# A change to a kernel

A Trainium2 kernel in raw Bass. Each change is traced through the code before it is run; then its result is given, and at the end why.

## The inputs

From the reference program:

~~~python
D_MODEL = 1024
BATCH = 1
SEQ = 1024
DEPTH = 1
D_MIX = D_MODEL
GLA_HEADS = 4
GLA_DV = D_MIX // 2 // GLA_HEADS
GLA_DK = GLA_DV // 2
GLA_RANK = 16
GLA_GATE_TAU = 16.0
GLA_CHUNK = 64
SWA_HEADS = 8
SWA_KV_HEADS = 2
SWA_HEAD_DIM = D_MIX // 2 // SWA_HEADS
SWA_WINDOW = 128
N_EXPERTS = 32
TOP_K = 4
D_FF = D_MODEL
SWIGLU_LIMIT = 7.0
SWIGLU_ALPHA = 1.702
MOE_BLOCK = 128
NORM_EPS = 1e-5
SPLIT_SIZES = (
    GLA_HEADS * GLA_DK,
    GLA_HEADS * GLA_DK,
    GLA_HEADS * GLA_DV,
    GLA_HEADS * GLA_DV,
    GLA_RANK,
    SWA_HEADS * SWA_HEAD_DIM,
    SWA_KV_HEADS * SWA_HEAD_DIM,
    SWA_KV_HEADS * SWA_HEAD_DIM,
)
D_IN = sum(SPLIT_SIZES)
D_CAT = GLA_HEADS * GLA_DV + SWA_HEADS * SWA_HEAD_DIM
kernel_name = "hymba_gla_swa_sink_moe"
_drawn_inputs = setup_inputs
def setup_inputs(seed: int = 0) -> dict:
    key = jax.random.key(seed)
    ks = jax.random.split(key, 20)
    f32 = jnp.float32
    def nrm(k, shape, scale):
        return jax.random.normal(k, shape, f32) * scale
    Ly = DEPTH
    return {
        "x": nrm(ks[0], (BATCH, SEQ, D_MODEL), 1.0),
        "norm1_g": 1.0 + nrm(ks[1], (Ly, D_MODEL), 0.02),
        "w_in": nrm(ks[2], (Ly, D_MODEL, D_IN), D_MODEL ** -0.5),
        "w_alpha_up": nrm(ks[3], (Ly, GLA_RANK, GLA_HEADS * GLA_DK), GLA_RANK ** -0.5),
        "b_alpha": nrm(ks[4], (Ly, GLA_HEADS * GLA_DK), 0.1) + 2.0,
        "gla_norm_g": 1.0 + nrm(ks[5], (Ly, GLA_DV), 0.02),
        "swa_sinks": nrm(ks[6], (Ly, SWA_HEADS), 0.5),
        "swa_norm_g": 1.0 + nrm(ks[7], (Ly, SWA_HEAD_DIM), 0.02),
        "w_out": nrm(ks[8], (Ly, D_CAT, D_MODEL), D_CAT ** -0.5),
        "norm2_g": 1.0 + nrm(ks[9], (Ly, D_MODEL), 0.02),
        "w_router": nrm(ks[10], (Ly, D_MODEL, N_EXPERTS), D_MODEL ** -0.5),
        "b_router": nrm(ks[11], (Ly, N_EXPERTS), 0.01),
        "w_glu": nrm(ks[12], (Ly, N_EXPERTS, D_MODEL, D_FF), D_MODEL ** -0.5),
        "b_glu": nrm(ks[13], (Ly, N_EXPERTS, D_FF), 0.01),
        "w_lin": nrm(ks[14], (Ly, N_EXPERTS, D_MODEL, D_FF), D_MODEL ** -0.5),
        "b_lin": nrm(ks[15], (Ly, N_EXPERTS, D_FF), 0.01),
        "w_down": nrm(ks[16], (Ly, N_EXPERTS, D_FF, D_MODEL), D_FF ** -0.5),
        "b_down": nrm(ks[17], (Ly, N_EXPERTS, D_MODEL), 0.01),
        "final_g": 1.0 + nrm(ks[18], (D_MODEL,), 0.02),
    }
def setup_inputs(seed=0):
    import zlib
    import numpy as np
    out = dict(_drawn_inputs(seed))
    spreads = {}
    factors = {'swa_sinks': 8.0, 'b_glu': 8.0, 'b_lin': 22.288, 'b_down': 8.0, 'final_g': 8.439}
    for name, (base, spread) in spreads.items():
        noise = np.random.default_rng([zlib.crc32(name.encode()), seed]).standard_normal(out[name].shape)
        drawn = base * np.exp(spread * noise) if base else spread * noise
        out[name] = __import__('jax').numpy.asarray(drawn.astype(out[name].dtype))
    for name, factor in factors.items():
        out[name] = (out[name] * factor).astype(out[name].dtype)
    return out
~~~

## The kernel

This version passes the check below. Parts that the changes do not touch are left out, as marked.

~~~python
from contextlib import ExitStack
import concourse.bass as bass
from concourse import mybir
F32, F32R = mybir.dt.float32, mybir.dt.float32r
I32, U32 = mybir.dt.int32, mybir.dt.uint32
ALU, ACT = mybir.AluOpType, mybir.ActivationFunctionType
AX_X = mybir.AxisListType.X
P = 128
SEQ, D = 1024, 1024
TILES = SEQ // P
KT = D // P
EPS = 1e-5
GLA_HEADS, GLA_DK, GLA_DV, RANK, CHUNK, TAU = 4, 64, 128, 16, 64, 16.0
PAIRS = GLA_HEADS // 2
CHUNKS = SEQ // CHUNK
SWA_HEADS, KV_HEADS, DH, WINDOW = 8, 2, 64, 128
# ... lines 17 to 25 left out
EXPERTS, TOP_K, DFF, LIMIT, ALPHA = 32, 4, 1024, 7.0, 1.702
GROUP_ROWS = 2 * P
MAX_GROUPS = (TOP_K * SEQ + EXPERTS * (GROUP_ROWS - 1)) // GROUP_ROWS
GROUPS = MAX_GROUPS + 1
BLOCKS = 2 * GROUPS
SPARE = TOP_K * SEQ
def project(nc, x, norm1_g, w_in, ident, qaT, kaT, va, ra, qbT, kbT, vbz):
    HALF = KT // 2
    SLOTS = 4
    units = [
# ... lines 36 to 41 left out
    with ExitStack() as ctx:
        def sb(name, shape, dt=F32):
            return ctx.enter_context(nc.sbuf_tensor(name, shape, dt))
        def sem(name):
            return ctx.enter_context(nc.semaphore(name))
        uTh, uTl = sb("uTh", [P, KT, SEQ], F32R), sb("uTl", [P, KT, SEQ], F32R)
        raw = sb("w_in_raw", [P, SLOTS, HALF, 256])
        wh, wl = sb("w_in_hi", [P, SLOTS, HALF, 256], F32R), sb("w_in_lo", [P, SLOTS, HALF, 256], F32R)
# ... lines 50 to 57 left out
        g1_loaded, eps_set, w_loaded = sem("g1_loaded"), sem("eps1_set"), [sem(f"w_in_loaded{i}") for i in range(SLOTS)]
        summed, rooted, inverted, normed = sem("x_summed"), sem("x_rooted"), sem("x_inverted"), sem("x_normed_s")
        uT_turned, uT_hi, uT_lo = sem("uT_turned"), sem("uT_hi"), sem("uT_lo")
        w_hi, w_lo, unit_done = sem("w_in_hi_s"), sem("w_in_lo_s"), sem("unit_done")
# ... lines 62 to 77 left out
        with nc.Block() as block:
# ... lines 79 to 104 left out
            def _(act):
# ... lines 106 to 117 left out
                def split(h):
                    act.wait_ge(w_loaded[h % SLOTS], arrived(h))
                    if h >= SLOTS:
                        act.wait_ge(unit_done, (h - SLOTS) // 2 + 1)
                    n = width(h // 2)
                    nc.scalar.activation(wh[:, h % SLOTS, :, 0:n], raw[:, h % SLOTS, :, 0:n], ACT.Copy).then_inc(w_hi, 1)
# ... lines 124 to 134 left out
            def _(dve):
# ... lines 136 to 151 left out
                def split(h):
                    dve.wait_ge(w_hi, h + 1)
                    n = width(h // 2)
                    nc.vector.tensor_tensor(wl[:, h % SLOTS, :, 0:n], raw[:, h % SLOTS, :, 0:n],
                                            wh[:, h % SLOTS, :, 0:n].bitcast(F32), ALU.subtract).then_inc(w_lo, 1)
# ... lines 157 to 167 left out
            def _(pe):
# ... lines 169 to 178 left out
                for n, (u, c, at, _, wide) in enumerate(outs):
# ... lines 180 to 185 left out
                    for k in range(KT):
                        slot, kk = (2 * u + k // HALF) % SLOTS, k % HALF
# ... lines 188 to 200 left out
def gla(nc, w_alpha_up, b_alpha, ident, qaT, kaT, va, vbz, cat):
    with ExitStack() as ctx:
        def sb(name, shape, dt=F32):
            return ctx.enter_context(nc.sbuf_tensor(name, shape, dt))
        def sem(name):
            return ctx.enter_context(nc.semaphore(name))
        zT = sb("zT", [RANK, SEQ])
        w_up, b_up = sb("w_alpha", [RANK, PAIRS * P]), sb("b_alpha", [P, PAIRS])
        soft, gate, cum = (sb(n, [P, PAIRS, SEQ]) for n in ("softplus", "log_gate", "log_gate_sum"))
# ... lines 210 to 391 left out
def swa(nc, swa_sinks, ident, qbT, kbT, vbz, cat):
    units = [(n, g) for n in range(TILES) for g in range(KV_HEADS)]
    with ExitStack() as ctx:
        def sb(name, shape, dt=F32):
            return ctx.enter_context(nc.sbuf_tensor(name, shape, dt))
        def sem(name):
            return ctx.enter_context(nc.semaphore(name))
# ... lines 399 to 538 left out
def mix_out(nc, x, w_out, gla_norm_g, swa_norm_g, norm2_g, w_router, b_router, ident, ra, cat, logits, h_rows, hn_rows):
    GG = GLA_HEADS + SWA_HEADS
    with ExitStack() as ctx:
        def sb(name, shape, dt=F32):
            return ctx.enter_context(nc.sbuf_tensor(name, shape, dt))
        def sem(name):
            return ctx.enter_context(nc.semaphore(name))
        raw = sb("w_out_raw", [P, 2, D])
        wh, wl = sb("w_out_hi", [P, KT, D], F32R), sb("w_out_lo", [P, KT, D], F32R)
# ... lines 548 to 562 left out
        w_loaded, w_hi, w_lo = [sem(f"w_out_loaded{i}") for i in range(2)], sem("w_out_hi_s"), sem("w_out_lo_s")
# ... lines 564 to 573 left out
        with nc.Block() as block:
# ... lines 575 to 604 left out
            def _(act):
# ... lines 606 to 610 left out
                for k in range(KT):
                    act.wait_ge(w_loaded[k % 2], 16 * (k // 2 + 1))
                    nc.scalar.activation(wh[:, k, :], raw[:, k % 2, :], ACT.Copy).then_inc(w_hi, 1)
# ... lines 614 to 622 left out
                def turn(t):
                    for half in range(2):
# ... lines 625 to 627 left out
                        nc.scalar.activation(cTh[:, half * 4:half * 4 + 4, :], ps_t[half][:].rearrange("p (k n) -> p k n", k=4),
                                             ACT.Copy).then_inc(t_hi, 1)
                root(0)
                turn(0)
                for t in range(TILES):
# ... lines 633 to 641 left out
                    nc.scalar.activation(rms2[:, t:t + 1], ss2[:, t:t + 1], ACT.Sqrt, bias=eps[:], scale=1.0 / D).then_inc(h_rooted, 1)
                    for half in range(2):
# ... lines 644 to 648 left out
                        nc.scalar.activation(hnT[:, half * 4:half * 4 + 4, :], ps_t[half][:].rearrange("p (k n) -> p k n", k=4),
                                             ACT.Copy).then_inc(hnT_done, 1)
            @block.vector
            def _(dve):
                nc.vector.memset(eps[:], EPS).then_inc(eps_set, 1)
                dve.wait_ge(gains_loaded, 16 * GG)
                for k in range(KT):
                    dve.wait_ge(w_hi, k + 1)
                    nc.vector.tensor_tensor(wl[:, k, :], raw[:, k % 2, :], wh[:, k, :].bitcast(F32), ALU.subtract).then_inc(w_lo, 1)
                def norm(t):
# ... lines 659 to 662 left out
                    nc.vector.reduce_sum(ss[:, GLA_HEADS:GG], sq[:, 512:D].rearrange("p (h v) -> p h v", v=DH), AX_X).then_inc(grouped, 1)
# ... lines 664 to 670 left out
                    nc.vector.tensor_tensor(a, a, rstd[:, 0:GLA_HEADS].unsqueeze(2).to_broadcast([P, GLA_HEADS, GLA_DV]), ALU.mult).then_inc(scaled, 1)
                    nc.vector.tensor_tensor(b, b, rstd[:, GLA_HEADS:GG].unsqueeze(2).to_broadcast([P, SWA_HEADS, DH]), ALU.mult).then_inc(scaled, 1)
# ... lines 673 to 677 left out
                def turn(t):
                    for half in range(2):
                        dve.wait_ge(t_hi, 2 * t + half + 1)
                        nc.vector.tensor_tensor(cTl[:, half * 4:half * 4 + 4, :], ps_t[half][:].rearrange("p (k n) -> p k n", k=4),
                                                cTh[:, half * 4:half * 4 + 4, :].bitcast(F32), ALU.subtract).then_inc(t_lo, 1)
# ... lines 683 to 686 left out
                for t in range(TILES):
# ... lines 688 to 703 left out
                    nc.vector.tensor_tensor(logits[:, t, :], ps_l[:, 0:EXPERTS], b_r[:], ALU.add).then_inc(logit_done, 1)
            @block.tensor
            def _(pe):
# ... lines 707 to 718 left out
                for t in range(TILES):
# ... lines 720 to 722 left out
                    for k in range(KT):
                        if t == 0:
                            pe.wait_ge(w_lo, k + 1)
# ... lines 726 to 735 left out
                    for half in range(2):
                        if t + 1 < TILES:
                            pe.wait_ge(t_lo, 2 * (t + 1) + half + 1)
                        for k in range(4):
                            c = (half * 4 + k) * P
                            last = nc.tensor.transpose(ps_t[half][:, k * P:(k + 1) * P], hn[:, c:c + P], ident[:])
                        last.then_inc(hn_turned, 1)
                    pe.wait_ge(hnT_done, 2 * t + 2)
                    if t:
                        pe.wait_ge(logit_done, t)
                    for k in range(KT):
                        mm = nc.tensor.matmul(ps_l[:, 0:EXPERTS], hnT[:, k, :], w_r[:, k, :], start=(k == 0), stop=(k == KT - 1))
                    mm.then_inc(logit_ready, 1)
def dispatch(nc, logits, gate, token_of, pair_of, group_expert, group_second, last_group):
    E, T = EXPERTS, TILES
    with ExitStack() as ctx:
        def sb(name, shape, dt=F32):
            return ctx.enter_context(nc.sbuf_tensor(name, shape, dt))
        def sem(name):
            return ctx.enter_context(nc.semaphore(name))
        best, where, where_f = sb("best", [P, T, 8]), sb("where", [P, T, 8], U32), sb("where_f", [P, T, 8])
# ... lines 757 to 763 left out
        before = sb("tiles_before", [P, T + 1, E])
# ... lines 765 to 772 left out
        ps_c = ctx.enter_context(nc.psum_tensor("count_ps", [P, 512], F32))
        ps_tok = ctx.enter_context(nc.psum_tensor("token_ps", [P, 512], F32))
        step, made, made0 = sem("dve_step"), sem("consts_made"), sem("ones_made")
        masked, prefixed = sem("routed_s"), sem("prefixed")
        gates_in, gates_exp = sem("gates_in"), sem("gates_exp")
        hot_ready, hot_used, tokens_ready = sem("hot_ready"), sem("hot_used"), sem("tokens_ready")
        with nc.Block() as block:
            @block.gpsimd
            def _(pool):
                nc.gpsimd.memset(ones[:], 1.0).then_inc(made0, 1)
                pool.wait_ge(made0, 1)
                nc.gpsimd.affine_select(out=below[:], in_=ones[:], compare_op=ALU.is_gt, fill=0.0, base=0,
                                        pattern=[[1, P]], channel_multiplier=-1).then_inc(made, 1)
                pairs_plus_1, spare_plus_1 = pair_iota[:], spare_iota[:]
                for ap, pattern, mult in ((e_iota[:], [[0, T], [1, E]], 0), (row_iota[:], [[1, P]], 0), (pairs_plus_1, [[1, TOP_K], [TOP_K * P, T]], TOP_K),
                                          (g_iota[:], [[1, GROUPS], [0, E]], 0), (spare_plus_1, [[0, GROUPS], [P, 2]], 1)):
                    base = 1 if ap is pairs_plus_1 else SPARE + 1 if ap is spare_plus_1 else 0
                    nc.gpsimd.iota(ap, pattern=pattern, base=base, channel_multiplier=mult, allow_small_or_imprecise_dtypes=True).then_inc(made, 1)
# ... lines 791 to 795 left out
            def _(dve):
                count = [0]
                def then(ins):
                    count[0] += 1
                    ins.then_inc(step, 1)
                    dve.wait_ge(step, count[0])
                v = nc.vector
                for t in range(T):
                    v.max(best[:, t, :], logits[:, t, :]).then_inc(step, 1)
                count[0] += T
                dve.wait_ge(step, count[0])
                for t in range(T):
                    v.max_index(where[:, t, :], best[:, t, :], logits[:, t, :]).then_inc(step, 1)
                count[0] += T
                dve.wait_ge(step, count[0])
                v.tensor_tensor(shifted[:], best[:, :, 0:TOP_K], best[:, :, 0:1].to_broadcast([P, T, TOP_K]), ALU.subtract).then_inc(gates_in, 1)
                then(v.tensor_copy(where_f[:], where[:]))
                dve.wait_ge(made, 6)
                for k in range(TOP_K):
                    v.tensor_tensor(hot[:, k], e_iota[:], where_f[:, :, k:k + 1].to_broadcast([P, T, E]), ALU.is_equal).then_inc(step, 1)
                count[0] += TOP_K
                dve.wait_ge(step, count[0])
# ... lines 818 to 839 left out
                for k in range(TOP_K):
                    v.tensor_tensor(tmp[:, k], hot[:, k], place[:], ALU.mult).then_inc(step, 1)
                count[0] += TOP_K
                dve.wait_ge(step, count[0])
# ... lines 844 to 878 left out
            def _(pe):
                pe.wait_ge(masked, 1)
                pe.wait_ge(made, 1)
                rows = mask[:].rearrange("p t e -> p (t e)")
                nc.tensor.matmul(ps_p[:, 0:T * E], below[:], rows, start=True, stop=True).then_inc(prefixed, 1)
                nc.tensor.matmul(ps_c[:, 0:T * E], ones[:], rows, start=True, stop=True).then_inc(prefixed, 1)
                for n in range(TOP_K * T):
                    pe.wait_ge(hot_ready, 2 * n + 2)
                    mm = nc.tensor.matmul(ps_tok[:, 0:BLOCKS], J[:, n % 4, :], R[:, n % 4, :], start=(n == 0), stop=(n == TOP_K * T - 1))
# ... lines 888 to 904 stand in the diff
        hTh, hTl = sb("hidT_hi", [P, 2, KT, P], F32R), sb("hidT_lo", [P, 2, KT, P], F32R)
        glu, sig, lin = sb("glu", [P, 2, DFF]), sb("glu_sigmoid", [P, 2, 512]), sb("lin", [P, 2, 512])
        hid = sb("hidden", [P, 2, DFF])
        y = sb("y", [P, 2, D])
# ... lines 909 to 930 stand in the diff
            return eng.value_load(last_group[0:1, 0:1], min_val=TOP_K * SEQ // GROUP_ROWS - 1, max_val=MAX_GROUPS - 1) + 1
        def expert_at(eng, s):
            return eng.value_load(group_expert[0:1, bass.ds(s, 1)], min_val=0, max_val=EXPERTS - 1)
# ... lines 934 to 1010 stand in the diff
                        act.wait_ge(swished, 2 * s + c)
                    nc.scalar.activation(sig[:, 0:nb], glu[:, 0:nb, c * 512:c * 512 + 512], ACT.Sigmoid, scale=ALPHA).then_inc(sig_done, 1)
                def piece(n, to, j, q):
# ... lines 1014 to 1031 stand in the diff
                    P0 = 4 if first else 8 * s
# ... lines 1033 to 1039 stand in the diff
                            if i in (2, 3):
                                piece(P0 + i - 2, hTh, 0, i - 2)
                            if i in (4, 5):
                                pieces2(P0 + i - 2, hTh, second_last, i - 4)
                            if i in (8, 9):
                                piece(P0 + i - 4, xTh, 0, i - 8)
                            if i in (10, 11):
                                pieces2(P0 + i - 4, xTh, second_next, i - 10)
# ... lines 1048 to 1054 stand in the diff
                        for q in (0, 1):
                            pieces2(P0 + 2 + q, xTh, second_next, q)
# ... lines 1057 to 1059 left out
                second = second_at(act, 0)
                for q in (0, 1):
# ... lines 1062 to 1080 stand in the diff
            @block.vector
# ... lines 1082 to 1104 stand in the diff
                    g = glu[:, 0:nb, c * 512:c * 512 + 512]
# ... lines 1106 to 1112 stand in the diff
                def swish(s, c, nb):
                    g = glu[:, 0:nb, c * 512:c * 512 + 512]
                    dve.wait_ge(sig_done, 2 * s + c + 1)
                    v.tensor_tensor(g, g, sig[:, 0:nb], ALU.mult).then_inc(swished, 1)
                def take_lin(s, c, bank, nb, done, units):
                    dve.wait_ge(half_done, done)
                    if not isinstance(s, int) or c:
                        dve.wait_ge(hid_done, 2 * s + c)
                    v.tensor_tensor(lin[:, 0:nb], ps_u[bank][:, 0:nb], rows_of(bias_l, c, nb), ALU.add).then_inc(unit_taken, 1)
                    dve.wait_ge(unit_taken, units + 1)
# ... lines 1123 to 1125 left out
                    v.scalar_tensor_tensor(out=hid[:, 0:nb, c * 512:c * 512 + 512], in0=lin[:, 0:nb], scalar=1.0,
                                           in1=glu[:, 0:nb, c * 512:c * 512 + 512], op0=ALU.add, op1=ALU.mult).then_inc(hid_done, 1)
# ... lines 1128 to 1138 stand in the diff
                    P0 = 4 if first else 8 * s
                    def bank(n):
                        return n % BANKS if first else unit_bank(n)
                    def evacuate(i):
                        if i in (2, 4):
                            for_blocks(dve, second, lambda nb: take_glu(s, i // 2 - 1, bank(i // 2 - 1), nb, base + i, 4 * s + i // 2 - 1))
# ... lines 1145 to 1150 left out
                    for i in range(UP if first else TURN):
                        if not first:
                            if i in (2, 3):
                                piece(P0 + i - 2, hTh, hTl, 0, i - 2)
                            if i in (4, 5):
                                pieces2(P0 + i - 2, hTh, hTl, second_last, i - 4)
                            if i in (8, 9):
                                piece(P0 + i - 4, xTh, xTl, 0, i - 8)
# ... lines 1159 to 1165 stand in the diff
                        for q in (0, 1):
                            pieces2(P0 + 2 + q, xTh, xTl, second_next, q)
                    evacuate(UP if first else TURN)
                second = second_at(dve, 0)
                for q in (0, 1):
# ... lines 1171 to 1178 stand in the diff
                last = second_at(dve, count - 1)
                for q in (0, 1):
# ... lines 1181 to 1187 stand in the diff
            def _(pe):
                count = groups_of(pe)
                def piece(n, of, j, q, guard=True):
                    if guard:
                        pe.wait_ge(piece_lo, n - 1)
                    for k in range(4):
                        c = (4 * q + k) * P
# ... lines 1195 to 1205 stand in the diff
                            k = 4 * k_half + kk
                            out = ps_u[bank][:, j]
                            nc.tensor.matmul(out, stat_hi[:, j, k, :], wh[:, slot, kk, :], start=(k == 0), stop=False)
                            nc.tensor.matmul(out, stat_hi[:, j, k, :], wl[:, slot, kk, :], start=False, stop=False)
# ... lines 1210 to 1216 stand in the diff
                    P0 = 4 if first else 8 * s
                    for i in range(UP if first else TURN):
                        if not first:
# ... lines 1220 to 1225 left out
                            if i == 8:
                                for j in (0, 1):
                                    pe.wait_ge(rows_loaded[j], 16 * (s + 2))
# ... lines 1229 to 1234 left out
                        if i % 2 == 0:
                            if unit >= 3:
                                pe.wait_ge(unit_taken, 4 * s + unit - 2)
                            elif not first:
# ... lines 1239 to 1241 left out
                                    pe.wait_ge(y_done, 2 * s + unit - 2)
                        if i == 0:
# ... lines 1244 to 1250 stand in the diff
                        for j in (0, 1):
                            pe.wait_ge(rows_loaded[j], 32)
                        for q in (0, 1):
                            piece(P0 + q, rows, 0, q)
                        for q in (0, 1):
                            pieces2(P0 + 2 + q, rows, second_next, q)
                second = second_at(pe, 0)
                for j in (0, 1):
                    pe.wait_ge(rows_loaded[j], 16)
# ... lines 1260 to 1273 left out
                for i in range(TURN - UP):
                    if i == 0:
# ... lines 1276 to 1282 stand in the diff
        def sb(name, shape, dt=F32):
            return ctx.enter_context(nc.sbuf_tensor(name, shape, dt))
        def sem(name):
            return ctx.enter_context(nc.semaphore(name))
# ... lines 1287 to 1296 left out
        with nc.Block() as block:
            @block.sync
            def _(sp):
                sp.dma_start(gf[:], final_g.partition_broadcast(P)).then_inc(g_loaded, 16)
                for t in range(TILES + 1):
                    if t < TILES:
                        if t >= BUFS:
                            sp.wait_ge(normed, t - BUFS + 1)
                        sp.dma_start(yt[:, t % BUFS], y_t[t]).then_inc(y_loaded[t % BUFS], 16)
                        sp.dma_start(ht[:, t % BUFS], h_t[t]).then_inc(h_loaded[t % BUFS], 16)
                    if t:
                        sp.wait_ge(normed, t)
                        sp.dma_start(o_t[t - 1], ot[:, (t - 1) % 2]).then_inc(stored[(t - 1) % 2], 16)
                for i in (0, 1):
                    sp.wait_ge(stored[i], 16 * (TILES // 2))
# ... lines 1312 to 1332 left out
            def _(act):
                act.wait_ge(eps_set, 1)
                for t in range(TILES):
# ... lines 1336 to 1338 left out
                    nc.scalar.activation(rms[:, t:t + 1], ss[:, t:t + 1], ACT.Sqrt, bias=eps[:], scale=1.0 / D).then_inc(rooted, 1)
def make_ident(nc, ctx):
    ident = ctx.enter_context(nc.sbuf_tensor("ident", [P, P], F32))
    zeroed, done = (ctx.enter_context(nc.semaphore(n)) for n in ("ident_zeroed", "ident_done"))
    with nc.Block() as block:
        @block.gpsimd
        def _(pool):
            nc.gpsimd.memset(ident[:], 0.0).then_inc(zeroed, 1)
            pool.wait_ge(zeroed, 1)
            nc.gpsimd.affine_select(out=ident[:], in_=ident[:], compare_op=ALU.not_equal, fill=1.0, base=0,
                                    pattern=[[-1, P]], channel_multiplier=1).then_inc(done, 1)
            pool.wait_ge(done, 1)
    return ident
# ... lines 1352 to 1357 stand in the diff
        ident = make_ident(nc, whole)
        logits, gate = keep("logits", [P, TILES, EXPERTS]), keep("gate", [P, TILES, TOP_K])
        token_of, pair_of = keep("token_of", [P, BLOCKS], U32), keep("pair_of", [P, BLOCKS], U32)
        group_expert, group_second, last_group = keep("group_expert", [1, GROUPS], I32), keep("group_second", [1, GROUPS], I32), keep("last_group", [1, 1], I32)
        with ExitStack() as mixer:
            def sb(name, shape, dt=F32):
                return mixer.enter_context(nc.sbuf_tensor(name, shape, dt))
            ra = sb("ra", [P, TILES, 512])
            with ExitStack() as attention:
                def at(name, shape):
                    return attention.enter_context(nc.sbuf_tensor(name, shape, F32, side="right"))
                qaT, kaT, va = at("qaT", [P, PAIRS, SEQ]), at("kaT", [P, PAIRS, SEQ]), at("va", [P, TILES, 512])
                qbT, kbT, vbz = at("qbT", [P, 4, SEQ]), at("kbT", [P, 1, SEQ]), at("vbz", [P, TILES, VZ])
                project(nc, x[0], norm1_g[0], w_in[0], ident, qaT, kaT, va, ra, qbT, kbT, vbz)
                cat = sb("cat", [P, TILES, D])
                gla(nc, w_alpha_up[0], b_alpha[0], ident, qaT, kaT, va, vbz, cat)
                swa(nc, swa_sinks[0], ident, qbT, kbT, vbz, cat)
# ... lines 1375 to 1381 stand in the diff
def kernel(**inputs):
    import numpy as np
# ... lines 1384 to 1395 left out
~~~

## The check

Each version is built for the chip and then run in the instruction-level simulator with its race detector on. The run must end, and the outputs must be finite and agree with the reference within bounds. A version can fail by a data race, a semaphore race, a deadlock, NaN or inf, wrong values, a read of memory that it has not written, or a refusal by the build. The simulator fills memory that was never written with NaN and refuses most reads of bytes that still belong to an earlier tile.

## Change 1, to the kernel above

~~~diff
--- before.py
+++ after.py
@@ -888,17 +888,18 @@
                     mm.then_inc(hot_used, 1)
                 pe.wait_ge(hot_used, TOP_K * T)
                 pe.sem_inc(tokens_ready, 1)
-def experts(nc, hn_rows, w_glu, b_glu, w_lin, b_lin, w_down, b_down, ident, token_of, group_expert, group_second, last_group, pair_of, y_rows):
-    SLOTS = 4
+def experts(nc, hn_rows, w_glu, b_glu, w_lin, b_lin, w_down, b_down, ident, token_of, group_expert, group_second, last_group, pair_of, y_rows, unused):
+    RAW, SLOTS = 6, 4
     LEAD = SLOTS - 1
     UP, TURN = 8, 12
+    POOL_HALVES = (7, 11)
     BANKS = 3
     with ExitStack() as ctx:
         def sb(name, shape, dt=F32):
             return ctx.enter_context(nc.sbuf_tensor(name, shape, dt))
         def sem(name):
             return ctx.enter_context(nc.semaphore(name))
-        raw = sb("w_raw", [P, SLOTS, 4, 512])
+        raw = sb("w_raw", [P, RAW, 4, 512])
         wh, wl = sb("w_hi", [P, SLOTS, 4, 512], F32R), sb("w_lo", [P, SLOTS, 4, 512], F32R)
         rows = sb("group_rows", [P, 2, D])
         xTh, xTl = sb("xT_hi", [P, 2, KT, P], F32R), sb("xT_lo", [P, 2, KT, P], F32R)
@@ -909,22 +910,36 @@
         bias_g, bias_l, bias_d = sb("glu_bias", [P, DFF]), sb("lin_bias", [P, DFF]), sb("down_bias", [P, D])
         ps_t = [ctx.enter_context(nc.psum_tensor(f"piece_ps{i}", [P, 512], F32)) for i in range(2)]
         ps_u = [ctx.enter_context(nc.psum_tensor(f"unit_ps{i}", [P, 2, 512], F32)) for i in range(BANKS)]
-        w_loaded = [sem(f"w_loaded{i}") for i in range(SLOTS)]
-        w_hi, w_lo, half_done = sem("w_hi_s"), sem("w_lo_s"), sem("half_done")
+        w_loaded = [sem(f"w_loaded{i}") for i in range(RAW)]
+        w_hi, w_lo, w_lo_pool, half_done = sem("w_hi_s"), sem("w_lo_s"), sem("w_lo_pool_s"), sem("half_done")
+        up_spread, down_spread, zeroed = sem("up_bias_spread"), sem("down_bias_spread"), sem("y_zeroed")
         unit_taken = sem("unit_taken")
         rows_loaded = [sem(f"rows_loaded{i}") for i in range(2)]
         turned, piece_hi, piece_lo = sem("piece_turned"), sem("piece_hi"), sem("piece_lo")
         up_bias_loaded, down_bias_loaded = sem("up_bias_loaded"), sem("down_bias_loaded")
         clipped, sig_done, swished = sem("glu_clipped"), sem("glu_sig_done"), sem("glu_swished")
         lin_clipped, hid_done = sem("lin_clipped"), sem("hid_done")
-        act_ended, gather_begun = sem("act_ended"), sem("gather_begun")
+        act_ended, pool_waited = sem("act_ended"), sem("pool_waited")
         y_done, y_stored = sem("y_done"), sem("y_stored")
         y_free = sem("y_free")
         mats = [m.rearrange("e (k p) n -> e p k n", p=P) for m in (w_glu, w_lin, w_down)]
         def halves_before(s):
             return TURN * s - (TURN - UP)
-        def units_before(s):
-            return 6 * s - 2
+        def in_turn(n, first):
+            return n + TURN - UP if first else n
+        def raw_slot(n, first):
+            return (in_turn(n, first) + 2) % RAW
+        def loads_to(n, s, first):
+            return n // RAW + 1 if first else 2 * s - 1 + (n + 8) // RAW
+        def by_pool(n, first):
+            return in_turn(n, first) % TURN in POOL_HALVES
+        def wait_lo(eng, n, s, first):
+            m = in_turn(n, first)
+            pool_done = m // TURN * 2 + sum(m % TURN >= h for h in POOL_HALVES)
+            if by_pool(n, first):
+                eng.wait_ge(w_lo_pool, pool_done if first else 2 * s + pool_done)
+            else:
+                eng.wait_ge(w_lo, m - pool_done + 1 - (4 if first else 0) if first else 10 * s - 4 + m - pool_done + 1)
         def unit_bank(n):
             return (n - 2) % BANKS
         def groups_of(eng):
@@ -934,77 +949,117 @@
         def second_at(eng, s):
             return eng.value_load(group_second[0:1, bass.ds(s, 1)], min_val=0, max_val=1)
         def for_blocks(eng, second, emit):
-            with eng.If(second == 1):
+            with eng.If(second == 0):
+                emit(1)
+            with eng.Else():
                 emit(2)
-            with eng.Else():
-                emit(1)
         with nc.Block() as block:
             @block.sync
             def _(sp):
                 count = groups_of(sp)
-                def load(matrix, expert, column_half, k_half, slot, before):
-                    if before is not None:
-                        sp.wait_ge(w_lo, before)
+                def load(n, s, first, matrix, expert):
+                    slot, column_half, k_half = raw_slot(n, first), n // 2 % 2, n % 2
+                    if not first or n >= RAW:
+                        wait_lo(sp, n - RAW, s, first)
                     sp.dma_start(raw[:, slot], mats[matrix][bass.ds(expert, 1), :, k_half * 4:k_half * 4 + 4, column_half * 512:column_half * 512 + 512]
                                  .rearrange("e p k n -> p (e k) n")).then_inc(w_loaded[slot], 16)
-                def load_up(s, base):
+                def load_up(s, first):
                     expert = expert_at(sp, s)
-                    for i in range(UP):
-                        free = base + i - SLOTS + 1
-                        load(i // 4, expert, i // 2 % 2, i % 2, i % SLOTS, free if not isinstance(free, int) or free > 0 else None)
-                def load_down(s, base):
-                    expert = expert_at(sp, s)
-                    for i in range(TURN - UP):
-                        load(2, expert, i // 2, i % 2, i % SLOTS, base + i - SLOTS + 1)
-                load_up(0, 0)
+                    for n in range(UP):
+                        load(n, s, first, n // 4, expert)
+                load_up(0, True)
                 with sp.Fori(1, count) as s:
-                    load_up(s, halves_before(s))
-                    load_down(s - 1, halves_before(s) + UP)
-                load_down(count - 1, halves_before(count))
+                    load_up(s, False)
+                    expert = expert_at(sp, s - 1)
+                    for n in range(UP, TURN):
+                        load(n, s, False, 2, expert)
+                expert = expert_at(sp, count - 1)
+                for n in range(TURN - UP):
+                    load(n, count, False, 2, expert)
             @block.gpsimd
             def _(pool):
                 count = groups_of(pool)
+                indices, index_ready = sb("row_tokens", [P, 2], U32), sem("index_ready")
+                places, place_ready = sb("row_pairs", [P, 2], U32), sem("place_ready")
                 def gather(s):
+                    second = second_at(pool, s)
+                    nc.gpsimd.tensor_copy(indices[:], token_of[:, bass.ds(s * 2, 2)]).then_inc(index_ready, 1)
+                    pool.wait_ge(index_ready, s + 1)
+                    pool.sem_inc(pool_waited, 1)
                     def fetch(j):
                         pool.indirect_dma_start(rows[:, j, :], None, hn_rows, bass.IndirectOffsetOnAxis(ap=indices[:, j:j + 1], axis=0)
                                                 ).then_inc(rows_loaded[j], 16)
-                    nc.gpsimd.tensor_copy(indices[:], token_of[:, bass.ds(s * 2, 2)]).then_inc(index_ready, 1)
-                    pool.wait_ge(index_ready, s + 1)
-                    pool.sem_inc(gather_begun, 1)
                     fetch(0)
-                    fetch(1)
+                    with pool.If(second == 0):
+                        pool.dma_start(rows[0:1, 1, :], hn_rows[0:1, :]).then_inc(rows_loaded[1], 16)
+                    with pool.Else():
+                        fetch(1)
                 def store(s):
+                    second = second_at(pool, s)
                     nc.gpsimd.tensor_copy(places[:], pair_of[:, bass.ds(s * 2, 2)]).then_inc(place_ready, 1)
                     pool.wait_ge(place_ready, s + 1)
                     pool.wait_ge(y_done, 2 * s + 4)
-                    pool.sem_inc(gather_begun, 1)
-                    for j in (0, 1):
+                    pool.sem_inc(pool_waited, 1)
+                    def send(j):
                         pool.indirect_dma_start(y_rows, bass.IndirectOffsetOnAxis(ap=places[:, j:j + 1], axis=0), y[:, j, :], None
                                                 ).then_inc(y_stored, 16)
-                    pool.wait_ge(y_stored, 32 * (s + 1))
-                    pool.sem_inc(y_free, 1)
-                places, place_ready, y_zeroed = sb("row_pairs", [P, 2], U32), sem("place_ready"), sem("y_zeroed")
-                nc.gpsimd.memset(y[:], 0.0).then_inc(y_zeroed, 1)
-                pool.wait_ge(y_zeroed, 1)
-                indices, index_ready = sb("row_tokens", [P, 2], U32), sem("index_ready")
-                pool.sem_inc(y_free, 1)
+                    send(0)
+                    with pool.If(second == 0):
+                        pool.dma_start(unused, y[0:1, 1, :]).then_inc(y_stored, 16)
+                    with pool.Else():
+                        send(1)
+                def split(n, s, first):
+                    base = 0 if first else halves_before(s)
+                    pool.wait_ge(w_hi, base + n + 1)
+                    if not first or n >= SLOTS:
+                        pool.wait_ge(half_done, base + n - SLOTS + 1)
+                    nc.gpsimd.tensor_tensor(wl[:, n % SLOTS], raw[:, raw_slot(n, first)], wh[:, n % SLOTS].bitcast(F32), ALU.subtract
+                                            ).then_inc(w_lo_pool, 1)
+                def spread_up(s):
+                    pool.wait_ge(up_bias_loaded, 32 * (s + 1))
+                    pool.sem_inc(pool_waited, 1)
+                    nc.gpsimd.partition_broadcast(bias_g[:], bias_g[0:1, :]).then_inc(up_spread, 1)
+                    nc.gpsimd.partition_broadcast(bias_l[:], bias_l[0:1, :]).then_inc(up_spread, 1)
+                def spread_down(s):
+                    pool.wait_ge(down_bias_loaded, 16 * (s + 1))
+                    pool.sem_inc(pool_waited, 1)
+                    nc.gpsimd.partition_broadcast(bias_d[:], bias_d[0:1, :]).then_inc(down_spread, 1)
+                nc.gpsimd.memset(y[:], 0.0).then_inc(zeroed, 1)
+                pool.wait_ge(zeroed, 1)
+                for j in (0, 1):
+                    pool.dma_start(unused, y[0:1, 1, :]).then_inc(y_stored, 16)
                 gather(0)
+                spread_up(0)
+                split(POOL_HALVES[0] - TURN + UP, 0, True)
                 pool.wait_ge(turned, 4)
                 gather(1)
+                split(POOL_HALVES[1] - TURN + UP, 0, True)
+                spread_up(1)
                 with pool.Fori(1, count) as s:
                     pool.wait_ge(turned, 8 * s)
                     gather(s + 1)
+                    spread_down(s - 1)
+                    split(POOL_HALVES[0], s, False)
+                    pool.wait_ge(y_stored, 32 * s)
+                    pool.sem_inc(y_free, 1)
+                    split(POOL_HALVES[1], s, False)
+                    spread_up(s + 1)
                     store(s - 1)
+                spread_down(count - 1)
+                pool.wait_ge(y_stored, 32 * count)
+                pool.sem_inc(y_free, 1)
                 store(count - 1)
+                pool.wait_ge(y_stored, 32 * (count + 1))
             @block.scalar
             def _(act):
                 count = groups_of(act)
-                def split(n, base, offset):
-                    slot = n % SLOTS
-                    act.wait_ge(w_loaded[slot], (base // SLOTS if isinstance(base, int) else offset) * 16 + 16 * (n // SLOTS + 1))
-                    if not isinstance(base, int) or base + n >= SLOTS:
-                        act.wait_ge(half_done, base + n - SLOTS + 1)
-                    nc.scalar.activation(wh[:, slot], raw[:, slot], ACT.Copy).then_inc(w_hi, 1)
+                def split(n, s, first):
+                    act.wait_ge(w_loaded[raw_slot(n, first)], 16 * loads_to(n, s, first))
+                    if not first:
+                        act.wait_ge(half_done, halves_before(s) + n - SLOTS + 1)
+                    elif n >= SLOTS:
+                        act.wait_ge(half_done, n - SLOTS + 1)
+                    nc.scalar.activation(wh[:, n % SLOTS], raw[:, raw_slot(n, first)], ACT.Copy).then_inc(w_hi, 1)
                 def sigmoid(s, c, nb, turns):
                     act.wait_ge(clipped, 2 * s + c + 1)
                     if turns or c:
@@ -1014,18 +1069,16 @@
                     act.wait_ge(turned, n + 1)
                     nc.scalar.activation(to[:, j, 4 * q:4 * q + 4, :], ps_t[q][:].rearrange("p (k n) -> p k n", k=4), ACT.Copy).then_inc(piece_hi, 1)
                 def pieces2(n, to, second, q):
-                    with act.If(second == 1):
-                        piece(n, to, 1, q)
-                    with act.Else():
+                    with act.If(second == 0):
                         act.wait_ge(piece_hi, n)
                         act.sem_inc(piece_hi, 1)
+                    with act.Else():
+                        piece(n, to, 1, q)
                 def load_up_bias(s):
                     expert = expert_at(act, s)
                     for to, of in ((bias_g, b_glu), (bias_l, b_lin)):
-                        act.dma_start(to[:], of[bass.ds(expert, 1), :].to_broadcast([P, DFF])).then_inc(up_bias_loaded, 16)
+                        act.dma_start(to[0:1, :], of[bass.ds(expert, 1), :]).then_inc(up_bias_loaded, 16)
                 def turn(s, first):
-                    base = 0 if first else halves_before(s)
-                    offset = None if first else 3 * s - 1
                     second, second_next = second_at(act, s), second_at(act, s + 1)
                     if not first:
                         second_last, last_expert = second_at(act, s - 1), expert_at(act, s - 1)
@@ -1033,7 +1086,7 @@
                     for i in range(UP if first else TURN):
                         if i == 1 and not first:
                             act.wait_ge(y_done, 2 * s)
-                            act.dma_start(bias_d[:], b_down[bass.ds(last_expert, 1), :].to_broadcast([P, D])).then_inc(down_bias_loaded, 16)
+                            act.dma_start(bias_d[0:1, :], b_down[bass.ds(last_expert, 1), :]).then_inc(down_bias_loaded, 16)
                         if i in (3, 5):
                             for_blocks(act, second, lambda nb: sigmoid(s, (i - 3) // 2, nb, not first))
                         if not first:
@@ -1048,7 +1101,7 @@
                         if i == 9:
                             act.wait_ge(hid_done, 2 * s + 2)
                             load_up_bias(s + 1)
-                        split(i + LEAD, base, offset)
+                        split(i + LEAD, s, first)
                     if first:
                         for q in (0, 1):
                             piece(P0 + q, xTh, 0, q)
@@ -1062,19 +1115,19 @@
                     piece(q, xTh, 0, q)
                 for q in (0, 1):
                     pieces2(2 + q, xTh, second, q)
-                for h in range(LEAD):
-                    split(h, 0, None)
+                for n in range(LEAD):
+                    split(n, 0, True)
                 turn(0, True)
                 with act.Fori(1, count) as s:
                     turn(s, False)
                 last, expert = second_at(act, count - 1), expert_at(act, count - 1)
                 act.wait_ge(y_done, 2 * count)
-                act.dma_start(bias_d[:], b_down[bass.ds(expert, 1), :].to_broadcast([P, D])).then_inc(down_bias_loaded, 16)
+                act.dma_start(bias_d[0:1, :], b_down[bass.ds(expert, 1), :]).then_inc(down_bias_loaded, 16)
                 for q in (0, 1):
                     piece(8 * count + q, hTh, 0, q)
                 for q in (0, 1):
                     pieces2(8 * count + 2 + q, hTh, last, q)
-                split(LEAD, halves_before(count), 3 * count - 1)
+                split(LEAD, count, False)
                 act.wait_ge(up_bias_loaded, 32 * (count + 1))
                 act.wait_ge(down_bias_loaded, 16 * count)
                 act.sem_inc(act_ended, 1)
@@ -1082,23 +1135,25 @@
             def _(dve):
                 count = groups_of(dve)
                 v = nc.vector
-                def split(n, base):
-                    slot = n % SLOTS
+                def split(n, s, first):
+                    if by_pool(n, first):
+                        return
+                    base = 0 if first else halves_before(s)
                     dve.wait_ge(w_hi, base + n + 1)
-                    if not isinstance(base, int) or base + n >= SLOTS:
+                    if not first or n >= SLOTS:
                         dve.wait_ge(half_done, base + n - SLOTS + 1)
-                    v.tensor_tensor(wl[:, slot], raw[:, slot], wh[:, slot].bitcast(F32), ALU.subtract).then_inc(w_lo, 1)
+                    v.tensor_tensor(wl[:, n % SLOTS], raw[:, raw_slot(n, first)], wh[:, n % SLOTS].bitcast(F32), ALU.subtract).then_inc(w_lo, 1)
                 dve.sem_inc(y_done, 2)
                 def piece(n, to_hi, to, j, q):
                     dve.wait_ge(piece_hi, n + 1)
                     v.tensor_tensor(to[:, j, 4 * q:4 * q + 4, :], ps_t[q][:].rearrange("p (k n) -> p k n", k=4),
                                     to_hi[:, j, 4 * q:4 * q + 4, :].bitcast(F32), ALU.subtract).then_inc(piece_lo, 1)
                 def pieces2(n, to_hi, to, second, q):
-                    with dve.If(second == 1):
-                        piece(n, to_hi, to, 1, q)
-                    with dve.Else():
+                    with dve.If(second == 0):
                         dve.wait_ge(piece_lo, n)
                         dve.sem_inc(piece_lo, 1)
+                    with dve.Else():
+                        piece(n, to_hi, to, 1, q)
                 def rows_of(bias, c, nb):
                     return bias[:, c * 512:c * 512 + 512].unsqueeze(1).to_broadcast([P, nb, 512])
                 def take_glu(s, c, bank, nb, done, units):
@@ -1106,7 +1161,7 @@
                     dve.wait_ge(half_done, done)
                     if not isinstance(s, int):
                         dve.wait_ge(hid_done, 2 * s)
-                    dve.wait_ge(up_bias_loaded, 32 * (s + 1))
+                    dve.wait_ge(up_spread, 2 * (s + 1))
                     v.tensor_tensor(g, ps_u[bank][:, 0:nb], rows_of(bias_g, c, nb), ALU.add).then_inc(unit_taken, 1)
                     dve.wait_ge(unit_taken, units + 1)
                     v.tensor_scalar(g, g, LIMIT, None, ALU.min).then_inc(clipped, 1)
@@ -1128,11 +1183,10 @@
                 def take_down(s, c, bank, nb, done):
                     dve.wait_ge(y_free, s + 1)
                     dve.wait_ge(half_done, done)
-                    dve.wait_ge(down_bias_loaded, 16 * (s + 1))
+                    dve.wait_ge(down_spread, s + 1)
                     v.tensor_tensor(y[:, 0:nb, c * 512:c * 512 + 512], ps_u[bank][:, 0:nb], rows_of(bias_d, c, nb), ALU.add).then_inc(y_done, 1)
                 def turn(s, first):
                     base = 0 if first else halves_before(s)
-                    units = 0 if first else units_before(s)
                     second, second_next = second_at(dve, s), second_at(dve, s + 1)
                     if not first:
                         second_last = second_at(dve, s - 1)
@@ -1159,7 +1213,7 @@
                             if i in (10, 11):
                                 pieces2(P0 + i - 4, xTh, xTl, second_next, i - 10)
                         evacuate(i)
-                        split(i + LEAD, base)
+                        split(i + LEAD, s, first)
                     if first:
                         for q in (0, 1):
                             piece(P0 + q, xTh, xTl, 0, q)
@@ -1171,8 +1225,8 @@
                     piece(q, xTh, xTl, 0, q)
                 for q in (0, 1):
                     pieces2(2 + q, xTh, xTl, second, q)
-                for h in range(LEAD):
-                    split(h, 0)
+                for n in range(LEAD):
+                    split(n, 0, True)
                 turn(0, True)
                 with dve.Fori(1, count) as s:
                     turn(s, False)
@@ -1181,7 +1235,7 @@
                     piece(8 * count + q, hTh, hTl, 0, q)
                 for q in (0, 1):
                     pieces2(8 * count + 2 + q, hTh, hTl, last, q)
-                split(LEAD, halves_before(count))
+                split(LEAD, count, False)
                 for c in (0, 1):
                     for_blocks(dve, last, lambda nb: take_down(count - 1, c, unit_bank(c), nb, halves_before(count) + 2 * c + 2))
             @block.tensor
@@ -1195,11 +1249,11 @@
                         last = nc.tensor.transpose(ps_t[q][:, k * P:(k + 1) * P], of[:, j, c:c + P], ident[:])
                     last.then_inc(turned, 1)
                 def pieces2(n, of, second, q):
-                    with pe.If(second == 1):
-                        piece(n, of, 1, q)
-                    with pe.Else():
+                    with pe.If(second == 0):
                         pe.wait_ge(turned, n)
                         pe.sem_inc(turned, 1)
+                    with pe.Else():
+                        piece(n, of, 1, q)
                 def half(stat_hi, stat_lo, slot, k_half, bank, nb):
                     for j in range(nb):
                         for kk in range(4):
@@ -1210,7 +1264,6 @@
                             last = nc.tensor.matmul(out, stat_lo[:, j, k, :], wh[:, slot, kk, :], start=False, stop=(k == KT - 1))
                     last.then_inc(half_done, 1)
                 def turn(s, first):
-                    base = 0 if first else halves_before(s)
                     second, second_next = second_at(pe, s), second_at(pe, s + 1)
                     if not first:
                         second_last = second_at(pe, s - 1)
@@ -1244,7 +1297,7 @@
                             pe.wait_ge(piece_lo, 4 if first else 8 * s)
                         if i == UP:
                             pe.wait_ge(piece_lo, P0 + 4)
-                        pe.wait_ge(w_lo, base + i + 1)
+                        wait_lo(pe, i, s, first)
                         operands = (xTh, xTl) if i < UP else (hTh, hTl)
                         for_blocks(pe, second if i < UP else second_last, lambda nb: half(*operands, i % SLOTS, i % 2, bank, nb))
                     if first:
@@ -1276,7 +1329,7 @@
                         pe.wait_ge(unit_taken, 4 * count)
                     if i == 2:
                         pe.wait_ge(y_done, 2 * count - 1)
-                    pe.wait_ge(w_lo, halves_before(count) + i + 1)
+                    wait_lo(pe, i, count, False)
                     for_blocks(pe, last, lambda nb: half(hTh, hTl, i % SLOTS, i % 2, unit_bank(i // 2), nb))
 def combine(nc, h_rows, y_rows, final_g, gate, out):
     with ExitStack() as ctx:
@@ -1352,6 +1405,7 @@
 def build(nc, x, norm1_g, w_in, w_alpha_up, b_alpha, gla_norm_g, swa_sinks, swa_norm_g, w_out, norm2_g, w_router, b_router,
           w_glu, b_glu, w_lin, b_lin, w_down, b_down, final_g, out):
     h_rows, hn_rows, y_rows = (nc.dram_tensor(n, [r, D], F32).ap() for n, r in (("h_rows", SEQ), ("hn_rows", SEQ), ("y_rows", SPARE + GROUP_ROWS)))
+    unused = nc.dram_tensor("unused_row", [1, D], F32).ap()
     with ExitStack() as whole:
         def keep(name, shape, dt=F32):
             return whole.enter_context(nc.sbuf_tensor(name, shape, dt))
@@ -1375,7 +1429,7 @@
             mix_out(nc, x[0], w_out[0], gla_norm_g[0], swa_norm_g[0], norm2_g[0], w_router[0], b_router[0], ident, ra, cat, logits, h_rows, hn_rows)
         dispatch(nc, logits, gate, token_of, pair_of, group_expert, group_second, last_group)
         experts(nc, hn_rows, w_glu[0], b_glu[0], w_lin[0], b_lin[0], w_down[0], b_down[0], ident, token_of, group_expert, group_second,
-                last_group, pair_of, y_rows)
+                last_group, pair_of, y_rows, unused)
         combine(nc, h_rows, y_rows, final_g, gate, out[0])
 _INS = ["x", "norm1_g", "w_in", "w_alpha_up", "b_alpha", "gla_norm_g", "swa_sinks", "swa_norm_g", "w_out", "norm2_g", "w_router",
         "b_router", "w_glu", "b_glu", "w_lin", "b_lin", "w_down", "b_down", "final_g"]
~~~

### Trace

1. The diff in order.
- `experts` head: `RAW` = 6, `SLOTS` = 4, `raw` grows from 4 to 6 slots of 8 KiB per partition (+16 KiB); a new `unused` argument.
- Semaphores: `w_loaded` has 6 entries; new `w_lo_pool`, `up_spread`, `down_spread`, `zeroed`, `pool_waited`; `gather_begun` goes.
- Index helpers: `in_turn`, `raw_slot`, `loads_to`, `by_pool`, `wait_lo`.
- `for_blocks` and each `pieces2`: branch sense turned to `second == 0`.
- SP: loads into `raw` by `raw_slot`, guarded by `wait_lo`.
- Pool: conditional gather and store, two `split`s per turn into `wl`, bias broadcasts, reordered waits.
- ACT: bias DMAs load one row; `split` uses the new slots.
- DVE: `split` skips pool halves; bias waits move to the spread semaphores.
- PE: `wait_lo` replaces the `w_lo` count.
- `build`: DRAM row `unused_row`, passed through.

2. Slots. In the first turn, n=0..7 has in_turn 4..11, so `raw_slot` gives 0,1,2,3,4,5,0,1. In later turns n=0..11 gives 2,3,4,5,0,1,2,3,4,5,0,1. The sequence is continuous at n=0 of s=1 (slot 2), and 12 is a multiple of 6. The tail with n=0..3 and s=count gives 2..5. PE and the splits index `wh` and `wl` by n%4; halves_before(s)=12s-4 is a multiple of 4, so these agree.

3. Load counts. First turn: n=0..5 expects 16, n=6,7 expects 32 on slots 0 and 1. At s=1, n=0 is slot 2, second load: 2·1-1+8//6 = 2. n=3: 1+11//6 = 2. n=4 is slot 0, third load: 1+12//6 = 3, correct. n=6 is slot 2, third load: 1+14//6 = 3. n=9: 1+17//6 = 3. n=10 is slot 0, fourth load: 1+18//6 = 4. At s=2, n=0 is slot 2, fourth load: 3+1 = 4. Each matches. Can two loads of one slot be in flight together? A reload waits on the low split of the prior content, which follows its `w_loaded` wait, so no.

4. `wait_lo`. Pool halves are in_turn mod 12 in (7, 11): first turn n=3 and 7, later n=7 and 11. First turn n=0: m=4, pool_done 0, value 4-0+1-4 = 1. n=3: pool, count 1. n=4: m=8, pool_done 1, value 8-1+1-4 = 4, with earlier DVE halves 0,1,2 and itself: 4. n=6: m=10, value 6. n=7: pool 2. At s=1: base 10s-4 = 6, matching six DVE halves. n=0 gives 7; n=7 pool: 2+1 = 3; n=8: 6+8-1+1 = 14, DVE halves 0..6 and 8 being eight, 6+8 = 14. n=10: 16; n=11: pool 4. s=2 starts at 17 = 20-4+0+1. This closes.

5. Reload waits use negative n with s symbolic: n=0 passes -6. m=-6, -6//12 = -1, so pool_done starts -2; -6%12 = 6, no addition: pool_done = -2. The DVE value is 10s-4-6+2+1 = 10s-7; at s=1 that is 3. Six halves before s=1 n=0 is first-turn n=2, the third DVE half: 3. n-RAW=-5: mod 7, pool; pool_done = -2+1 = -1; 2s-1 = 1, first-turn n=3. Correct. -1: mod 11, pool_done 0, 2s = 2: first-turn n=7. First-turn n=6 reuses half 0, `wait_lo(0)` = 1. The tail n=0..3 with s=count uses -6..-3; `2 * s + pool_done` is a register expression as before. The DVE or Pool completion of the low split also follows ACT's high split, through `w_hi`. So every raw reader has ended.

6. Is PE's `wl` consumption complete? `wait_lo(n)` waits only the one engine that made half n, and that engine's write is the one read. `wh` was complete before it. Pool's slot reuse waits `half_done` >= base+n-3, the same form as DVE's. First n=3 has no wait and n=7 waits 4. Could ACT overwrite `wh` slot while Pool still reads? ACT's split n+4 waits `half_done` past half n, which follows PE's wait on Pool's split.

7. Deadlock at Pool order, first turn. Prologue: zero `y`, two DMAs adding 32 to `y_stored`, `gather(0)`, `spread_up(0)`, split n=3, wait turned 4, `gather(1)`, split n=7, `spread_up(1)`. `spread_up(1)` needs `up_bias_loaded` 64. In ACT `load_up_bias(s + 1)` sits at i==9, reached only in non-first turns; first-turn issue lies in partly omitted lines 1048 to 1061. The old `take_glu` at s=1 required 64 too while its own later load in turn 1 supplies s=2, so a load for 1 must come by the end of the first turn. Does that load depend on anything Pool does after? It follows hidden use of the biases in turn 0, which needs halves 0..7, and split n=7 precedes it on Pool. No cycle.

8. `gather(1)` before split n=7: it needs turned 4, met by the preamble pieces of group 0. Pool's `rows[:, 1]` overwrite follows `turned`; with second==0 PE increments `turned` itself after waiting, so count stays 4. It issues DMAs without waiting. Fine.

9. Loop at s=1: waits turned 8, which covers first-turn pieces 4..7 (rows of group 1). Then `gather(2)`, `spread_down(0)`: `down_bias_loaded` 16, issued by ACT at i==1 after `y_done` 2s = 2, seeded by DVE. Split n=7, then y_stored 32 and `y_free`, split n=11, `spread_up(2)`, `store(0)`. Split n=7 needs `w_hi` of half 7, issued at ACT i=4, and half_done base+4, i.e. PE half 3 finished. PE at i<7 needs only halves before. `take_down(0)` needs `down_spread` 1 and `y_free` 1; it belongs to units 4 and 5 (halves 8..11), whose banks are then freed.

10. Does split n=11 on Pool depend on anything Pool does after it? ACT issues split 11 at i=8; before that come the `bias_d` DMA behind its `y_done` wait, pieces, sigmoids and the earlier splits. `half_done` base+8 requires PE half 7 done, i.e. wait on Pool n=7, already done. `spread_up(2)` needs ACT's i==9: `hid_done` 2s+2 = 4, from group 1's lin half, PE halves up to 7. `store(0)` waits y_done 4: DVE `take_down` for c=0,1, which is after half 11 and so after Pool's n=11. DVE's take for group 1 uses up_spread(1), done in the prologue. No cycle shows.

11. Next trip: Pool waits turned 16 and gathers. Is PE blocked meanwhile? `store(0)` waits on `y_done` 4, coming after the end of PE turn 1; PE in turn 2, i=0..6, needs DVE-made halves 0..6, not Pool-made ones. ACT i==1 at s=2 waits `y_done` 4, then loads bias; Pool `store(0)` passes likewise. At the last trip s=count-1, `gather(count)` reads the spare group: `GROUPS` = `MAX_GROUPS`+1 supplies it, as before.

12. Bias races. ACT writes `bias_g[0:1]` for s+1 after `hid_done` 2s+2; Pool's broadcast s ended earlier since DVE waited `up_spread`. The broadcast has input row 0 within its own output: same bytes rewritten from partition 0, core-crossing. Does another core read partition 0 while core 0 writes it? The values are identical. Two consecutive broadcasts touch different buffers. `bias_d` overwrite waits `y_done` 2s, which covers all takes of group s-2.

13. `up_spread` is incremented twice by back-to-back Pool instructions; the DVE waits the even total. The final ACT wait `up_bias_loaded` 32(count+1) matches `spread_up` up to count. `y_stored`: 32 seeded, 32 per store; the loop waits 32s after s-1 stores and the seed: total 32·(1+s-1). Correct. A wait before the next store means at most two DMAs share the count and the full total is required. The final wait is 32(count+1).

14. `y_stored` prologue DMAs both write `unused` without order between them: two writes of the same DRAM row from the same Pool queue. The Trainium skill states that two DMAs through the same engine are not ordered when they write. Both issue after `zeroed`; the first wait on `y_stored` is much later, at s=1. So are these two overlapping writes a data race under the detector? Both write identical zeros, yet "two accesses to the same memory that nothing orders" covers write-write regardless of value. Whether the detector distinguishes DMAs of one queue is not printed. Stores in loop write `unused` only once per group and after the `y_stored` wait, so those are ordered.

15. Uninitialised `rows` and `y`. With second==0, `rows[0:1, 1]` is fetched but `piece` j=1 is skipped everywhere, and `half` runs with nb=1. `y[0:1,1]` is zeroed at the start. `y_rows` rows of second blocks are then spare only, read by no pair. The dummy gather increments 16, so PE's waits hold.

16. Other semaphores: waits inside one-sided branches. `pool.If` both arms add 16, and `y_stored` and `rows_loaded[1]` stay uniform. `pool_waited` is increased by Pool's own `sem_inc`; no printed line waits for it, as with `gather_begun`. `partition_broadcast` and `tensor_tensor` operands lie in SBUF, legal on GpSimd; the F32 view of `wh` matches DVE's former operands.

17. Space: 16 KiB added to `raw`. Printed tiles: raw 48, wh+wl 64, rows 8, xT 8+8/… in full xTh, xTl 8 each, hTh, hTl 8 each, glu 8, sig 4, lin 4, hid 8, y 8, biases 12: 48+64+8+32+8+4+4+8+8+12 = 196 KiB. Kept: ident 0.5, logits 1, gate 0.125, token_of and pair_of: MAX_GROUPS = (4096+8160)//256 = 47, BLOCKS 96, 384 bytes each, the two group rows 192 bytes each, last_group 4 and four 8-byte index tiles aside. In bytes: 200704+512+1024+128+768+384+4+16 = 203540, below about 208 KiB by about 9 KiB. It fits.

18. Weighing. Slot, count and wait arithmetic hold on every trip tried, and no deadlock appears. The residual doubt is step 14's pair of unordered writes to `unused`, plus the in-place broadcast. The pair is an overlap with no wait between, on every run, though same-queue and same-value. The riskiest other access, Pool's read of `raw` slots being reloaded, closes with `wait_lo(sp, n - RAW, s, first)`. A pass is the slightly likelier forecast; a data race at the two prologue DMAs is the alternative.

Verdict before the run: it passes the check (chance of passing: 57 in 100).

### Result

The version failed with a data race.

~~~text
RaceCondition: Single-core race (core 0)
WRITE(unused_row) without proper synchronization with prior op WRITE(unused_row) that updates y_stored to 16, but this WRITE only waited on y_stored >= 0. Both are SDMA packets (numbered per (queue, engine) ring, over the whole run, in the order their producers registered them): prior is packets on SWDGE queue 0 (qPoolDynamic) engines 0,1,2,3,4,5,6,7,8,9,10,11,12,13,14,15 (#49 on engine 0); current is packets on SWDGE queue 0 (qPoolDynamic) engines 0,1,2,3,4,5,6,7,8,9,10,11,12,13,14,15 (#50 on engine 0): same ring (engine 0), but no packet from #49 up to (not including) #50 carries DMB or WB,  [cut]
Prior Instruction I-5397 :  PL DMACopy wait:S[y_zeroed]>=1 out=[dt.float32@unused_row_set:[[64, 16], [1, 1], [1, 64]]] in=[dt.float32@y_set+1024:[[2048, 1], [64, 16], [1, 64]]] queue=qPoolDynamic mode=Copy oob_is_err=True cce_op=AluOpType.bypass single_packet=False ant_dge_precooked=False  update:S[y_stored]+=16
Current Instruction I-5398 :  PL DMACopy out=[dt.float32@unused_row_set:[[64, 16], [1, 1], [1, 64]]] in=[dt.float32@y_set+1024:[[2048, 1], [64, 16], [1, 64]]] queue=qPoolDynamic mode=Copy oob_is_err=True cce_op=AluOpType.bypass single_packet=False ant_dge_precooked=False  update:S[y_stored]+=16
~~~

## Why change 1 failed

Another version passed the same check. Against the failing version (the hunks that bear on the fault; 3 others are left out):

~~~diff
--- before.py
+++ after.py
@@ -1005,7 +1006,7 @@
                                                 ).then_inc(y_stored, 16)
                     send(0)
                     with pool.If(second == 0):
-                        pool.dma_start(unused, y[0:1, 1, :]).then_inc(y_stored, 16)
+                        pool.dma_start(unused[0:1], y[0:1, 1, :]).then_inc(y_stored, 16)
                     with pool.Else():
                         send(1)
                 def split(n, s, first):
@@ -1027,7 +1028,7 @@
                 nc.gpsimd.memset(y[:], 0.0).then_inc(zeroed, 1)
                 pool.wait_ge(zeroed, 1)
                 for j in (0, 1):
-                    pool.dma_start(unused, y[0:1, 1, :]).then_inc(y_stored, 16)
+                    pool.dma_start(unused[j:j + 1], y[0:1, 1, :]).then_inc(y_stored, 16)
                 gather(0)
                 spread_up(0)
                 split(POOL_HALVES[0] - TURN + UP, 0, True)
@@ -1405,10 +1406,11 @@
 def build(nc, x, norm1_g, w_in, w_alpha_up, b_alpha, gla_norm_g, swa_sinks, swa_norm_g, w_out, norm2_g, w_router, b_router,
           w_glu, b_glu, w_lin, b_lin, w_down, b_down, final_g, out):
     h_rows, hn_rows, y_rows = (nc.dram_tensor(n, [r, D], F32).ap() for n, r in (("h_rows", SEQ), ("hn_rows", SEQ), ("y_rows", SPARE + GROUP_ROWS)))
-    unused = nc.dram_tensor("unused_row", [1, D], F32).ap()
+    unused = nc.dram_tensor("unused_rows", [2, D], F32).ap()
     with ExitStack() as whole:
         def keep(name, shape, dt=F32):
             return whole.enter_context(nc.sbuf_tensor(name, shape, dt))
+        first_sem = whole.enter_context(nc.semaphore("before_the_stages")).num + 1
         ident = make_ident(nc, whole)
         logits, gate = keep("logits", [P, TILES, EXPERTS]), keep("gate", [P, TILES, TOP_K])
         token_of, pair_of = keep("token_of", [P, BLOCKS], U32), keep("pair_of", [P, BLOCKS], U32)
~~~

The prologue loop `for j in (0, 1):` issues `pool.dma_start(unused, y[0:1, 1, :]).then_inc(y_stored, 16)` twice. Both DMAs write the whole of the one row in `nc.dram_tensor("unused_row", [1, D], F32)`. `pool.wait_ge(zeroed, 1)` precedes both, and nothing stands between them; the first `y_stored` wait comes inside the `Fori`. The message names this pair: I-5397 raises `y_stored` to 16, and I-5398, on the same `qPoolDynamic` ring, has waited only for `y_stored >= 0`.

The deciding rule is on the Trainium skill's DMA page: two DMAs on one engine and queue are not ordered in their writes; the shared queue is not a substitute for a wait on the completion semaphore. The message agrees.

The repair declares `unused_rows` with two rows and sends DMA `j` to `unused[j:j + 1]`, so the two writes no longer overlap. That is a cure, not a silencing. The stores in the loop use `unused[0:1]`, and each is issued after a full `pool.wait_ge(y_stored, 32 * s)`, which covers the seeds and earlier stores.

A chip would not give wrong output here: both DMAs copy the same zeros from `y`, and no printed line reads `unused`. Only the checker objects (not run on a chip).

The trace in hindsight. Step 14 found the pair, then left it open: "Whether the detector distinguishes DMAs of one queue is not printed". It left room for the shared queue to excuse the overlap, though it had itself said that equal values do not. The check printed above fails a version for a data race, and the skill's rule, which the step itself stated, gives the writes of one queue no ordering. Two `dma_start` lines to one row with no `wait_ge` between them settled it before the run.

Step 18 then called the overlap present "on every run" and still forecast a pass, weighing a certain fault as a doubt.

Step 17 mentions four 8-byte index tiles; only two are printed, `indices` and `places`, and its 16 bytes and total are right. The slot, count and `wait_lo` arithmetic of steps 2 to 5 recounts correctly.

Step 12's in-place broadcast, its other doubt, was closed only by equal values. The message does not name it, and no printed hunk of the passing version touches it; what a chip does is not run.

To carry over. When a change adds dummy DMAs only to raise a semaphore count, check that no two in flight write the same destination without a completion wait between them; a shared queue and identical data do not order them.
